# A change to a kernel

A Trainium2 kernel in raw Bass. Each change is traced through the code before it is run; then its result is given, and at the end why.

## The inputs

From the reference program:

~~~python
D_MODEL = 1024
BATCH = 1
SEQ = 1024
DEPTH = 1
CHUNK = 64
S5_WIDTH = 512
S5_GROUP = 16
S5_GROUPS = S5_WIDTH // S5_GROUP
S5_STATE = 64
CONV_WIDTH = 512
CONV_K = 3
ATTN_HEADS = 8
HEAD_DIM = 64
ATTN_WIDTH = ATTN_HEADS * HEAD_DIM
Q_BLOCK = 128
N_BRANCH = 3
MIX_WIDTH = S5_WIDTH + CONV_WIDTH + ATTN_WIDTH
D_FF = 4 * D_MODEL
IN_WIDTH = S5_WIDTH + 3 * CONV_WIDTH + 3 * ATTN_WIDTH + ATTN_HEADS + N_BRANCH * D_MODEL
EPS = 1e-6
NEG_INF = -1e30
N_HEADS = 4
MIX_W = N_HEADS * HEAD_DIM
N_BRANCH_2 = 4
ATT_LEFT_CHUNKS = 8
ATT_BAND = (ATT_LEFT_CHUNKS + 1) * CHUNK
REL_MAX = 256
REL_SIZE = REL_MAX + CHUNK
NEG_BIG = -1e30
HG_BLOCK = 16
LOG_FLOOR = 1e-30
GM_BLOCK = 128
GM_GROUPS = N_HEADS
GM_GROUP_W = MIX_W // GM_GROUPS
CONV_W = 4
LRU_C = 8.0
FFN_HIDDEN = ((8 * D_MODEL // 3 + 255) // 256) * 256
IN_SIZES = [MIX_W] * 11 + [N_BRANCH_2 * D_MODEL]
IN_COLS = sum(IN_SIZES)
_first_inputs = second_inputs
_narrow_inputs = second_inputs
def setup_inputs(seed=0):
    out = dict(first_inputs(seed))
    for name, value in second_inputs(seed + 1).items():
        if name != "x":
            out[name + "_2"] = value
    return out
def setup_inputs(seed=0):
    import zlib
    import numpy as np
    out = dict(_drawn_inputs(seed))
    spreads = {}
    factors = {'b_gate': 8.0,
     's5_a_re': 8.0,
     's5_b_re': 3.307,
     's5_b_im': 3.329,
     's5_c_re': 3.293,
     's5_c_im': 3.295}
    for name, (base, spread) in spreads.items():
        noise = np.random.default_rng([zlib.crc32(name.encode()), seed]).standard_normal(out[name].shape)
        drawn = base * np.exp(spread * noise) if base else spread * noise
        out[name] = __import__('jax').numpy.asarray(drawn.astype(out[name].dtype))
    for name, factor in factors.items():
        out[name] = (out[name] * factor).astype(out[name].dtype)
    return out
~~~

## The kernel

This version passes the check below. Parts that the changes do not touch are left out, as marked.

~~~python
# ... lines 1 to 3 stand in the diff
import concourse.bass as bass
from concourse import mybir
from concourse.alu_op_type import AluOpType as ALU
P = 128
L = 1024
D = 1024
KT = D // P
HALF = 512
HD = 64
EPS = 1e-6
S5_G, S5_P, S5_H = 32, 64, 16
PAIRS = S5_G // 2
T = 8
CH = L // T
FOX_HEADS = 8
FF1 = 4096
BAND_HEADS = 4
LEFT = 512
BAND = LEFT + P
# ... lines 23 to 30 left out
AX = mybir.AxisListType
U_, X_, B_, C_, Q_, K_, V_, F_, GATE1 = 0, 4, 8, 12, 16, 20, 24, 28, 29
N1 = 53
AQ, AK, AV, BQ, BF, BI, BG, CU, CV, DX, DG, GATE2 = 0, 2, 4, 6, 8, 10, 12, 14, 16, 18, 20, 22
# ... lines 35 to 45 left out
COUNTERS = []
class Lane:
    def __init__(self, engine, sem, start):
        self.engine, self.sem = engine, sem
        self.n = start
        self.here = self.per = 0
# ... lines 52 to 54 left out
    def after(self, *marks):
        for m in marks:
            if m is not None:
                self.engine.wait_ge(m[0], m[1])
        return self.engine
    def then(self, *marks):
        return self.after((self.sem, self.n), *marks)
    def mark(self, instruction):
        instruction.then_inc(self.sem, self.unit)
        self.n = self.n + self.unit
        self.here += self.unit
        return (self.sem, self.n)
    def last(self):
        return (self.sem, self.n)
    def turn_ago(self, mark):
        return (self.sem, mark[1] - self.per)
class Count(Lane):
    def __init__(self, sem, unit=16):
        self.sem, self.unit = sem, unit
        COUNTERS.append(self)
        self.n = self.here = self.per = 0
@contextmanager
def loop(nc, turns, per):
    start = {c: c.n for c in per}
    fixed = {c: c.n for c in COUNTERS if c not in per}
    with nc.Fori(0, turns) as i:
# ... lines 81 to 83 left out
        assert all(c.here == per[c] for c in per), [(c.sem.name, c.here) for c in per]
        assert all(c.n is fixed[c] for c in fixed), [c.sem.name for c in fixed if c.n is not fixed[c]]
# ... lines 86 to 91 left out
def _build(nc, ctx, t, out):
    def sb(at, name, shape, dt=F32, line=LINE):
        fill = -(-(-nc.sbuf_base // 32) * 32) % line // 4
        if 4 * math.prod(shape[1:]) >= line and fill:
            at.enter_context(nc.sbuf_tensor(name + "_fill", [P, fill], F32))
        return at.enter_context(nc.sbuf_tensor(name, shape, dt))
    def sem(name):
        return ctx.enter_context(nc.semaphore(name))
    def scratch(name, shape):
        return nc.dram_tensor(name, shape, F32, kind="Internal").ap()
    proj1, proj2 = scratch("proj1", (N1, P, L)), scratch("proj2", (N2, P, L))
    mixed1 = scratch("mixed1", (12, P, L))
    mixed2 = scratch("mixed2", (8, P, L))
    x0, x1, x2, x3 = (scratch(n, (KT, P, L)) for n in ("x0", "x1", "x2", "x3"))
    fox_cum = scratch("fox_cum", (FOX_HEADS, L))
    fox_log = scratch("fox_log", (P, L * FOX_HEADS // P))
    s5_u = scratch("s5_u", (4 * P, T, CH))
    V = Lane(nc.vector, sem("vector"), 1024)
    A = Lane(nc.scalar, sem("scalar"), 1024)
    G = Lane(nc.gpsimd, sem("gpsimd"), 1024)
    PE = Lane(nc.tensor, sem("tensor"), 1024)
    load = Count(sem("load"))
    store = Count(sem("store"))
    loads = [Count(sem(f"load{n}")) for n in range(2)]
    stores = [Count(sem(f"store{n}")) for n in range(2)]
    outs = [Count(sem(f"out{n}")) for n in range(2)]
    x_in_sem = [Count(sem(f"x_in{n}")) for n in range(KT)]
    u_in = [Count(sem(f"u_in{n}")) for n in range(4)]
    s5_in = Count(sem("s5_in"))
    dl_in = Count(sem("dl_in"))
# ... lines 122 to 128 stand in the diff
    SP = nc.sync
    background = []
    class Woven:
        def __init__(self, tiles, n_tiles, points):
            self.tiles, self.n_tiles, self.points = tiles, n_tiles, points
            self.done = self.passed = 0
            self.base, self.ahead, self.aim = 0, 0.0, n_tiles
        def __enter__(self):
            background.append(self)
            return self
        def point(self, n):
            self.passed += n
            self.upto(self.base + int((self.aim - self.base) * min(self.passed, self.points) / self.points))
        def again(self, points, kept=0):
            self.base, self.passed, self.points, self.aim = self.done, 0, points, self.n_tiles - kept
        def beside(self, us):
            self.ahead += us / TILE_US
            whole = int(self.ahead)
            self.ahead -= whole
            self.upto(self.done + whole)
        def whole(self):
            self.upto(self.done + (1 - self.done) % KT)
        def upto(self, n):
            while self.done < min(n, self.n_tiles):
                next(self.tiles)
# ... lines 154 to 160 left out
    def point(n=1):
        for b in background:
            b.point(n)
# ... lines 164 to 172 left out
    ident = sb(ctx, "ident", [P, P])
    causal = sb(ctx, "causal", [P, P])
# ... lines 175 to 179 left out
    wide = ctx.enter_context(nc.psum_tensor("wide", [P, L], F32))
    bank = [ctx.enter_context(nc.psum_tensor(f"bank{i}", [P, HALF], F32)) for i in (6, 7)]
# ... lines 182 to 185 left out
        at = VEC[name][0]
# ... lines 187 to 189 left out
    G.mark(G.then().affine_select(out=ident[:], in_=ident[:], compare_op=ALU.not_equal, fill=1.0, base=0,
                                  pattern=[[-1, P]], channel_multiplier=1))
    G.mark(G.then().memset(causal[:], 0.0))
    G.mark(G.then().affine_select(out=causal[:], in_=causal[:], compare_op=ALU.is_ge, fill=-1e30, base=0,
                                  pattern=[[-1, P]], channel_multiplier=1))
# ... lines 195 to 197 left out
    s_split = sem("split")
# ... lines 199 to 202 left out
    def split_unit(b, slot, fills, pieces=1):
        nc.scalar.wait_ge(s_raw[slot], 16 * fills)
        nc.scalar.wait_ge(s_mm, b + 1)
        nc.scalar.copy(whi[:, slot, :], raw[:, slot, :]).then_inc(s_whi, 1)
        nc.gpsimd.wait_ge(s_whi, b + 3)
        n = KT * P // pieces
        for at in range(0, KT * P, n):
# ... lines 210 to 212 left out
    def fetch_unit(b, slot):
        if not (isinstance(b, int) and b < 2):
            SP.wait_ge(s_split, b + 1)
        SP.dma_start(raw[:, slot, :], t["stream"][b]).then_inc(s_raw[slot], 16)
# ... lines 217 to 221 left out
    def products(i, base, per_turn, n_out, tiles, rhs, evict, ahead=False):
        packed = n_out * tiles == 8 * per_turn
        for o in range(n_out):
            at = (used["blocks"] + o) % 2
            reads, out_pair = pair_read[at], pair[at]
            for k in range(tiles):
                n = o * tiles + k if packed else 8 * o + k
                w, slot = n % 8, (base + n // 8) % 2
# ... lines 230 to 252 left out
    def stage(turns, per_turn, n_out, tiles, rhs, evict, per=None, ahead=False):
# ... lines 254 to 270 left out
    pair_read = [Count(sem(f"pair_read{n}"), 1) for n in range(2)]
# ... lines 272 to 291 left out
    def spread_inv_sqrt(rstd, scale, mark, g=1, rows=False, between=None):
# ... lines 293 to 316 left out
        def __init__(self, tiles, rhs, split=False, final=False):
# ... lines 318 to 322 left out
        def tile(self, o, h, k):
            b = self.base + o
            slot, half = b % 2, slice(h * HALF, (h + 1) * HALF)
            reads, out = pair_read[self.pairs[o]], pair[self.pairs[o]][:, half]
            if not self.begun:
                self.begun = True
                if not self.split:
                    split_unit(b + 1, 1 - slot, (b + 1) // 2 + 1, 4 if b else 1)
                if not self.final:
                    fetch_unit(b + 3, 1 - slot)
            if k == 0 and h == 0:
                nc.tensor.wait_ge(s_split, b + 3)
                nc.tensor.wait_ge(reads.sem, reads.n)
            hi, lo = self.rhs(o, k)
            w_hi, w_lo = (x[:, slot, k * P:(k + 1) * P] for x in (whi, wlo))
            for n_pass, (wt, a) in enumerate(((w_hi, hi), (w_hi, lo), (w_lo, hi))):
                last = nc.tensor.matmul(out, wt, a[:, half], start=k == 0 and n_pass == 0,
                                        stop=k == self.tiles - 1 and n_pass == 2)
            if k == self.tiles - 1:
                if h == 0:
                    self.ready[o, h] = PE.mark(last)
                else:
                    last.then_inc(s_mm, 1)
                    self.ready[o, h] = (s_mm, b + 3)
                    if o == 0 and not self.final:
                        split_unit(b + 2, slot, b // 2 + 2, 4)
                        fetch_unit(b + 4, slot)
# ... lines 350 to 359 left out
    def half_root(n, ps, scale, mark, rows=None):
# ... lines 361 to 377 left out
    def bridge(tail, tail_evict, y, squares, x, x_ready, sq, gain, out_dram, next_gain, head=None, head_evict=None,
               last_square=None):
        halves = [slice(h * HALF, (h + 1) * HALF) for h in range(2)]
# ... lines 381 to 397 left out
        added, split, done = {}, {}, {0: [], 1: []}
        lag = (2, KT)
        def add(h, k):
            yk, half = y[:, k, halves[h]], halves[h]
            if not next_gain:
                scaled = V.mark(V.after(y_scale[h], x_ready[k]).scalar_tensor_tensor(yk, yk, col(gain, k), bank[h][:],
                                                                                     ALU.mult, ALU.mult))
                if k in (0, 2, 4, 6):
                    added[h, k] = G.mark(G.after(scaled, x_ready[k]).tensor_tensor(yk, yk, x(k)[:, half], ALU.add))
                else:
                    added[h, k] = V.mark(V.then().tensor_tensor(yk, yk, x(k)[:, half], ALU.add))
                SP.wait_ge(*added[h, k])
                stores[k % 2].mark(SP.dma_start(out_dram[k][:, half], yk))
                return
            V.mark(V.after(y_scale[h]).tensor_tensor(yk, yk, bank[h][:], ALU.mult))
            added[h, k] = V.mark(V.then(x_ready[k]).scalar_tensor_tensor(yk, yk, col(gain, k), x(k)[:, half],
                                                                        ALU.mult, ALU.add))
            if h:
                SP.wait_ge(*added[1, k])
                stores[k % 2].mark(SP.dma_start(out_dram[k], y[:, k, :]))
        def step(h, k):
# ... lines 419 to 428 left out
            free = (done[h][k - 2],) if k > 1 else (done[0][-1], summed) if h else ()
            a = A.mark(A.after(*free).activation(sq(h, k % 2), yk, ACT.Square))
            PE.after(split[h, k])
            head.tile(0, h, k)
            if k >= lag[h]:
                head.tile(1, h, k - lag[h])
# ... lines 435 to 449 left out
        if next_gain:
            for k in range(KT - lag[0], KT):
                head.tile(1, 0, k)
# ... lines 453 to 461 left out
        if next_gain:
            for k in range(KT - lag[1], KT):
                head.tile(1, 1, k)
# ... lines 465 to 477 left out
    def to_dram(dst, row, buf, n=2):
        def evict(i, o, psum, ready, read):
            slot = o % 2
            stored = outs[slot].last()
            done = read(V.after(ready, stored).tensor_tensor(buf[:, slot, :], psum[:], rs[:], ALU.mult))
# ... lines 483 to 496 left out
    def transposes(dst, src, n, width, src_mark, rows=P, free=None, between=None, after=None):
        done = free
        for j0 in range(0, n, 4):
            m = min(4, n - j0)
            if between:
                between()
            PE.after(src_mark, done)
            for j in range(m):
                dst_j = bank[0][:, j * width:(j + 1) * width]
                if rows == P:
                    last = nc.tensor.transpose(dst_j, src(j0 + j), ident[:])
                else:
                    last = nc.tensor.matmul(dst_j, src(j0 + j), ident[0:rows, 0:rows], start=True, stop=True)
            ready = PE.mark(last)
            done = A.mark(A.after(ready).copy(dst[:, j0:j0 + m, :], bank[0][:, 0:m * width]
                                              .rearrange("p (j n) -> p j n", j=m)))
            if after:
                after()
        return done
    def short_conv(at, stored):
        xin, gb, gc = (sb(at, "cv" + n, [P, L]) for n in "xbc")
        y = gc
        convolved = []
        def fetch(i):
            for row in (X_, B_, C_):
                SP.wait_ge(*stored[row + i])
            if i:
                SP.wait_ge(*convolved[i - 1])
                SP.wait_ge(*stores[1].last())
            for buf, row in ((xin, X_), (gb, B_), (gc, C_)):
                loads[0].mark(SP.dma_start(buf[:], proj1[i + row]))
        def tile(i):
            arrived = loads[0].last()
# ... lines 530 to 700 stand in the diff
            G.mark(G.then().memset(edge[0:64, LEFT + 64:], -1e30))
# ... lines 702 to 719 stand in the diff
            bb = sb(keep, "s5_b", [P, 4, PAIRS, S5_H])
            cc = sb(keep, "s5_c", [P, 2, PAIRS, S5_H])
            dg = sb(keep, "s5_dg", [S5_H, S5_G])
            pw = sb(keep, "s5_pw", [P, 2, PAIRS, T + 1])
            tm = sb(keep, "s5_tm", [P, 16, PAIRS])
            row = sb(keep, "s5_row", [P, 2, CH])
# ... lines 726 to 729 left out
            lre, dt, ang, turn, mag, cos, sin = r[0:7]
# ... lines 731 to 733 left out
            def ts(o, x, s1, op, s2=None, op2=None):
                if op2 is None:
# ... lines 736 to 739 left out
            def cmul(ore, oim, xre, xim, yre, yim, t0, t1):
                yield tt(t0, xre, yre, ALU.mult)
                yield tt(t1, xim, yim, ALU.mult)
                yield tt(ore, t0, t1, ALU.subtract)
                yield tt(t0, xre, yim, ALU.mult)
                yield tt(t1, xim, yre, ALU.mult)
# ... lines 746 to 810 left out
            with ExitStack() as at:
# ... lines 812 to 814 left out
                arrived = [x_in_sem[k].mark((nc.scalar if k < 4 else SP).dma_start(x[:, k, :], x_in[k])) for k in range(KT)]
# ... lines 816 to 818 left out
                halves = [slice(h * HALF, (h + 1) * HALF) for h in range(2)]
# ... lines 820 to 825 left out
                for k in range(KT):
                    g = col("g_pre_mix", k)
                    a = A.mark(A.after(arrived[k]).activation(act_hi[:, k, :], x[:, k, :], ACT.Copy, scale=g))
                    split = V.mark(V.after(a).scalar_tensor_tensor(act_lo[:, k, :], x[:, k, :], g,
# ... lines 830 to 893 left out
            def chunks(n):
                SP.wait_ge(*stored[U_ + n])
# ... lines 896 to 996 left out
            copied = [None, None]
# ... lines 998 to 1025 left out
            SP.wait_ge(*stored[F_])
# ... lines 1027 to 1112 left out
    def hgrn_constants(at):
        masks = sb(at, "hg_mask", [P, LEVELS, P // 2])
        reset = sb(at, "hg_reset", [P, L])
        heads = sb(at, "hg_heads", [P, P])
        lb = sb(at, "hg_lb", [P, 3, 2])
        def beside(head):
            if head == 2:
                x, oml, tmp = lb[:, 0, :], lb[:, 1, :], lb[:, 2, :]
                logits = vec[:, VEC["lb"][0]:VEC["lb"][0] + 2]
                v = V.mark(nc.vector.tensor_tensor(x, logits, logits, ALU.subtract))
                a = A.mark(A.after(v).activation(x, x, ACT.Exp))
                V.mark(V.after(a).reciprocal(tmp, x))
                V.mark(V.then().tensor_tensor(tmp, tmp, x, ALU.mult))
                V.mark(V.then().tensor_tensor(x, tmp, tmp, ALU.subtract))
                V.mark(V.then().tensor_scalar(oml, x, -1.0, 1.0, ALU.mult, ALU.add))
            for n in range(max(0, 3 * head - 3), min(3 * head, LEVELS)):
                w = P >> (n + 1)
                m = masks[:, n, :].rearrange("p (a w) -> p a w", w=w)
                G.mark(G.then().memset(masks[:, n, :], 1.0))
                G.mark(G.then().affine_select(out=m, in_=m, compare_op=ALU.is_ge, fill=0.0, base=0,
                                              pattern=[[-2 * w, P // (2 * w)], [0, w]], channel_multiplier=1))
                G.mark(G.then().affine_select(out=m, in_=m, compare_op=ALU.is_ge, fill=0.0, base=w - 1,
                                              pattern=[[2 * w, P // (2 * w)], [0, w]], channel_multiplier=-1))
            if head == 3:
                G.mark(G.then().memset(reset[:], 1.0))
                G.mark(G.then().memset(reset[:].rearrange("p (a b) -> p a b", b=P)[:, :, 0:1], 0.0))
                G.mark(G.then().memset(heads[:], 0.0))
# ... lines 1140 to 1145 stand in the diff
        masks, reset, heads, lb = constants
        band_read, band_out = [V.last(), A.last(), PE.last(), *(s.last() for s in bias_load)], stores[0].last()
        with ExitStack() as at:
            sets = [[sb(at, f"hg_{n}0", [P, L]) for n in ("q", "v", "g", "k", "b")]]
            f, e, qd, o = (sb(at, "hg_" + n, [P, L]) for n in ("f", "e", "qd", "o"))
            t0, t1, part = sb(at, "hg_t0", [P, 2, NT, 2, P // 2]), sb(at, "hg_t1", [P, 2, L]), sb(at, "hg_pt", [P, 2, HALF])
            sc, vt = sb(at, "hg_sc", [P, NT, 2, P]), sb(at, "hg_vt", [P, 2, NT, P])
            sets.append([sb(at, f"hg_{n}1", [P, L]) for n in ("q", "v", "g", "k", "b")])
            st = sb(at, "hg_st", [P, NT + 1, P])
            dec = sb(at, "hg_dec", [P, NT])
# ... lines 1156 to 1158 left out
            kt, kd = t1[:, 0, :].rearrange("p (n m) -> p n m", n=NT), t1[:, 1, :]
            banks = ((wide[:, 0:HALF], wide[:, HALF:L]), (bank[0][:], bank[1][:]))
            bank_read = [[band_read[0], band_read[0]], [band_read[0], band_read[0]]]
            G.mark(G.then().memset(st[:], 0.0))
# ... lines 1163 to 1165 left out
            def fetch(i):
                if i:
                    SP.wait_ge(*band_out)
                for buf, row in zip((f, *sets[i][0:4]), (BF, BQ, BI, BG)):
                    SP.wait_ge(*stored[row + i])
                    hg_in[i].mark(SP.dma_start(buf[:], proj2[row + i]))
# ... lines 1172 to 1194 left out
            def levels(i):
# ... lines 1196 to 1206 left out
                def factors(n, exps):
                    w, sl = P >> (n + 1), n % 2
                    q4, k4, e4, t4 = (split_at(x, n) for x in (q[:], kf[:], e[:], t1[:, sl, :]))
                    V.then(exps, zeroed, done.get((n - 2, 1)))
                    for h in range(2):
                        rows = slice(h * HD, (h + 1) * HD)
# ... lines 1213 to 1216 left out
                def scores(n):
                    sl = n % 2
                    for j in range(2):
                        PE.after(factored[n], bank_read[sl][j])
                        for m in range(4):
                            x = 4 * j + m
                            last = nc.tensor.matmul(banks[sl][j][:, m * P:(m + 1) * P], t1[:, sl, x * P:(x + 1) * P],
                                                    t0[:, sl, x, :, :].rearrange("p h n -> p (h n)"), start=True, stop=True)
                        done[n, j] = PE.mark(last)
                def masked(n):
                    w = P >> (n + 1)
                    for h in range(2):
                        mask = masks[:, n, :].unsqueeze(1).to_broadcast([P, NT, P // 2])
# ... lines 1230 to 1236 left out
                exps = exponents(0)
                own = V.mark(V.then(stored_o).tensor_tensor(o[:], q[:], kf[:], ALU.mult))
                factors(0, exps)
                point(4)
                for n in range(LEVELS):
                    scores(n)
                    if n + 1 < LEVELS:
                        exps = exponents(n + 1)
# ... lines 1245 to 1271 left out
            def state(i, exps):
# ... lines 1273 to 1338 left out
    def gmlp_lru(ops, stored, freed):
# ... lines 1340 to 1342 left out
        for row in range(CU, GATE2):
            SP.wait_ge(*stored[row])
# ... lines 1345 to 1351 left out
        NT = L // P
        u, v = sb(at, "gm_u", [P, 2, L]), sb(at, "gm_v", [P, 2, L])
        rstd = sb(at, "gm_r", [P, L])
        vt = sb(at, "gm_vt", [P, 2, NT, P])
# ... lines 1356 to 1408 left out
        for mark in freed:
# ... lines 1410 to 1421 left out
        convolved, read = [], None
# ... lines 1423 to 1489 left out
    def merge(ops, proj, gate_row, branches, gate_bias, gates, m, parts, stored, rows_stored, late_splits):
        tiles = 12 // branches if branches == 3 else 2
        n_out = KT * branches
        fetched, opened = {}, {}
# ... lines 1494 to 1507 left out
        def evict(i, o, psum, ready, read):
# ... lines 1509 to 1512 left out
            if br == 0:
                done = read(V.then(ready, opened[o]).tensor_tensor(m, g, psum[:], ALU.mult))
            else:
                free = (G.sem, G.n - (branches == 4 and br > 1))
                done = read(V.then(ready, opened[o], free).tensor_tensor(part, g, psum[:], ALU.mult))
# ... lines 1518 to 1538 left out
    mixed_in = [Count(sem(f"mixed_in{n}")) for n in range(12)]
    gate_in = [Count(sem(f"gate_in{n}")) for n in range(4)]
# ... lines 1541 to 1567 left out
        stage(3, 2, 2, KT, rhs, evict, per={A: 2, G: 2}, ahead=True)
        last_square = []
        bridge(TwoBlocks(KT, act_rhs, split=True), tail_evict, y, squares, lambda k: late.hl[:, k, :].bitcast(F32), x_ready,
               late.square_row, gain, out_dram, next_gain, TwoBlocks(KT, act_rhs), head_evict, last_square)
    def first_hidden(late, gated):
# ... lines 1573 to 1588 left out
        free = ()
        return swiglu if gated else relu2
    def mlp(late, x_dram, gain, out_dram, next_gain, groups, gated, head_evict=None):
# ... lines 1592 to 1611 left out
        for n, tiles in enumerate(groups):
# ... lines 1613 to 1624 left out
            def evict(i, o, psum, ready, read, n=n, final=final):
# ... lines 1626 to 1628 left out
                else:
                    done = read(V.after(ready).tensor_tensor(dst, dst, psum[:], ALU.add))
# ... lines 1631 to 1643 left out
            stage(3 if final else 4, 2, 2, tiles, hidden_rhs, evict, per={A: 2, G: 2} if final else None,
                  ahead=final)
# ... lines 1646 to 1662 left out
    with ExitStack() as at:
        buf = sb(at, "p1", [P, 2, L])
        rows = [F_] + [U_ + n for n in range(4)] + [Q_ + n for n in range(12)]
        rows += [row + n for n in range(4) for row in (X_, B_, C_)] + [GATE1 + n for n in range(24)]
        rows = rows[3:]
        n = len(rows)
        stored = {}
# ... lines 1670 to 1676 left out
        def evict_u(n, slot, psum, ready, read):
            v = read(V.after(ready, outs[slot].last()).tensor_tensor(
                buf[:, slot, :].rearrange("p (j m) -> p j m", j=T), psum[:].rearrange("p (m j) -> p j m", j=T),
                rs[:].rearrange("p (m j) -> p j m", j=T), ALU.mult))
            SP.wait_ge(*v)
            outs[slot].mark(SP.dma_start(s5_u.rearrange("(n p) j m -> n p (j m)", p=P)[n], buf[:, slot, :]))
        def evict_row(o, half, psum, ready, read):
            v = read(V.after(ready).tensor_tensor(buf[:, o, half], psum, rs[:, half], ALU.mult))
            if half.start:
                SP.wait_ge(*v)
                outs[o].mark(SP.dma_start(proj1[F_], buf[:, o, :]))
        def evict_u_half(o, half, psum, ready, read):
            m = slice(half.start // T, half.stop // T)
            v = read(V.after(ready).tensor_tensor(buf[:, o, :].rearrange("p (j m) -> p j m", j=T)[:, :, m],
                                                  psum.rearrange("p (m j) -> p j m", j=T),
# ... lines 1692 to 1695 left out
        def evict_third(staged, ready):
            v = V.mark(V.after(ready).tensor_tensor(staged.rearrange("p (j m) -> p j m", j=T),
                                                    wide[:].rearrange("p (m j) -> p j m", j=T),
                                                    rs[:].rearrange("p (m j) -> p j m", j=T), ALU.mult))
            SP.wait_ge(*v)
            return store.mark(SP.dma_start(s5_u.rearrange("(n p) j m -> n p (j m)", p=P)[1], staged))
        first_two = TwoBlocks(KT, act_rhs)
# ... lines 1703 to 1709 stand in the diff
            w.upto(w.done + 1)
            weighed, normalised, mixed_out = PE.last(), V.last(), stores[0].last()
            for r in range(12):
                ops.load(r, mixed1[r], into=8 + r if r < 4 else None, *{0: (weighed, A.last(), stores[1].last()), 9: (normalised, mixed_out)}.get(r, ()))
            gates = [gates1[:, 0, :], gates1[:, 1, :], buf[:, 0, :]]
            for r in range(4):
# ... lines 1716 to 1718 left out
            merging = merge(ops, proj1, GATE1, 3, "b_gate", gates, buf[:, 1, :], [rs[:], rs[:]],
                            [(stored[GATE1 + 8 * br], outs[0].last()) for br in range(3)],
                            lambda: [s.last() for s in outs], {0: (8, 12)})
            next(merging)
            ops.split(4, 8)
        advance(n, n)
        next(merging)
    with ExitStack() as at:
# ... lines 1727 to 1729 left out
        mlp(late, x1, "g_post_mlp", x2, "norm_mix_pre", (8, 8, 8, 8), False, first_rows(proj2, AQ, late.x))
        barrier()
    with ExitStack() as at:
        buf = sb(at, "p2", [P, 2, L])
        stored = {row: outs[row - AQ].last() for row in (AQ, AQ + 1)}
        rows = [AK, AV, AK + 1, AV + 1, *range(BQ, N2)]
        def evict(i, o, psum, ready, read):
            to_dram(proj2, rows[o] - o, buf)(i, o, psum, ready, read)
            stored[rows[o]] = outs[o % 2].last()
        with Woven(products(0, used["units"], 52, 52, KT, act_rhs, evict), 52 * KT, 1) as w:
# ... lines 1740 to 1746 stand in the diff
            ops = Operands(at, 8, "m2")
            w.again(84)
            gmlp_lru(ops, stored, freed)
            gates2 = sb(at, "m2g", [P, 4, L])
            merging = merge(ops, proj2, GATE2, 4, None, [gates2[:, n, :] for n in range(4)], buf[:, 0, :], [rs[:], buf[:, 1, :]],
                            [(V.last(), A.last()), (), (), [s.last() for s in outs]], lambda: [s.last() for s in outs], {})
            next(merging)
        advance(52, 52)
        next(merging)
# ... lines 1756 to 1768 left out
def _stream(x):
# ... lines 1770 to 1774 left out
    parts = [_tiles(f), w[U_:U_ + 1], w[U_ + 2:X_], w[Q_:F_], *conv, _tiles(w_in[:, n_f + FOX_HEADS:])]
# ... lines 1776 to 1790 left out
    tiles = np.concatenate([p.reshape(-1, P, P) for p in parts] + [np.zeros((8, P, P), np.float32)])
    return _units(tiles)
def _lay_out(x):
    def cols(v):
        return v.reshape(-1, P).T
    pairs = lambda v: v.reshape(PAIRS, P).T
# ... lines 1797 to 1845 left out
~~~

## The check

Each version is built for the chip and then run in the instruction-level simulator with its race detector on. The run must end, and the outputs must be finite and agree with the reference within bounds. A version can fail by a data race, a semaphore race, a deadlock, NaN or inf, wrong values, a read of memory that it has not written, or a refusal by the build. The simulator fills memory that was never written with NaN and refuses most reads of bytes that still belong to an earlier tile.

## Change 1, to the kernel above

~~~diff
--- before.py
+++ after.py
@@ -1,3 +1,4 @@
+import itertools
 import math
 from contextlib import ExitStack, contextmanager
 import numpy as np
@@ -122,7 +123,8 @@
     lru_in = Count(sem("lru_in"))
     hg_in = [Count(sem(f"hg_in{n}")) for n in range(2)]
     glu_in = [Count(sem(f"glu_in{n}")) for n in range(2)]
-    qk_in = Count(sem("qk_in"))
+    qk_in = [Count(sem(f"qk_in{n}")) for n in range(2)]
+    own_in = [Count(sem(f"own_in{n}")) for n in range(2)]
     v_in = Count(sem("v_in"))
     x0_out = Count(sem("x0_out"))
     bias_load = [Count(sem(f"bias{n}")) for n in range(2)]
@@ -530,171 +532,201 @@
             def w(tap):
                 return vec[:, bass.ds(i + (VEC["conv_w"][0] + tap * 4), 1)]
             V.mark(V.after(arrived).tensor_tensor(xin[:], gc[:], xin[:], ALU.mult))
+            yield
             V.mark(V.then().tensor_scalar(y[:], xin[:], w(2), None, ALU.mult))
             for back in (1, 2):
+                yield
                 V.mark(V.then().scalar_tensor_tensor(y[:, back:], xin[:, :L - back], w(2 - back), y[:, back:],
                                                      ALU.mult, ALU.add))
+            yield
             v = V.mark(V.then().tensor_tensor(y[:], y[:], gb[:], ALU.mult))
             convolved.append(v)
             SP.wait_ge(*v)
             stores[1].mark(SP.dma_start(mixed1[i + 4], y[:]))
+            yield
         def beside(head):
             if 2 <= head < 6:
-                tile(head - 2)
+                yield from tile(head - 2)
             if 1 <= head < 5:
                 fetch(head - 1)
         return beside
-    def attention(heads, tiles, src, rows, stored, mixed, row0, head_bias, add_bias, name, beside=None, first_queue=nc.sync):
+    def attention(pairs, tiles, src, rows, stored, mixed, row0, head_bias, name, beside, first_queue=nc.sync):
         entered, settled = [x.last() for x in (V, A, G, PE, load, store, *loads)], [x.last() for x in stores]
         for engine in (nc.vector, nc.scalar, nc.gpsimd, nc.sync):
             for m in entered:
                 engine.wait_ge(*m)
         NT = L // P
-        halves = src.rearrange("b (h p) n -> (b h) p n", h=2)
         with ExitStack() as at:
-            raw_qk, raw_v = sb(at, name + "x", [P, 2, L]), sb(at, name + "v", [P, L])
-            qh, ql, ks = (sb(at, name + n, [P, 2, L], F32R) for n in ("qh", "ql", "ks"))
-            vt = sb(at, name + "vt", [P, 2, NT, P])
-            bias, bias_in, bias_fixed = head_bias(at)
-            keys = [(k1 - k0) // P for q0, k0, k1 in tiles]
-            s, pe = sb(at, name + "s", [P, 3, L]), sb(at, name + "pe", [P, sum(keys), P])
-            pt, o, st = sb(at, name + "pt", [P, NT, P]), sb(at, name + "o", [P, L]), sb(at, name + "st", [P, 3, 2])
-            arrived, bias_ready, split, scores, biased, values_in, weighed = {}, {}, {}, {}, {}, {}, {}
-            v_read = {}
-            def fetch(h):
-                queue = SP if h else first_queue
-                if h:
-                    SP.wait_ge(*split[h - 1])
+            qk, raw_v = sb(at, name + "x", [P, 2, 2, L]), sb(at, name + "v", [P, L])
+            vt = sb(at, name + "vt", [P, NT, P])
+            bias_first, bias_ahead, add_bias = head_bias(at)
+            s, pt = sb(at, name + "s", [P, 2, 2, L]), sb(at, name + "pt", [P, 2, NT, P])
+            o, st = sb(at, name + "o", [P, L]), sb(at, name + "st", [P, 2, 2, 2])
+            arrived, scored, v_read, copied, turned, weighed, out_in = {}, {}, {}, {}, {}, {}, {}
+            state = {"bank": None, "o_read": None, "scores_read": None}
+            def fetch(i):
+                queue = SP if i else first_queue
                 for n in range(3):
-                    queue.wait_ge(*stored[rows[n] + h // 2])
+                    queue.wait_ge(*stored[rows[n] + i])
+                if i > 1:
+                    SP.wait_ge(*scored[i - 2])
                 for n in range(2):
-                    for half in range(2):
-                        arrived[h] = qk_in.mark(queue.dma_start(raw_qk[half * HD:(half + 1) * HD, n, :],
-                                                             halves[h + 2 * rows[n]]))
-                if h % 2 == 0:
-                    if h:
-                        SP.wait_ge(*v_read[h - 2])
-                    v_in.mark(queue.dma_start(raw_v[:], src[h // 2 + rows[2]]))
-                if h > 1:
-                    SP.wait_ge(*biased[h - 2])
-                bias_in(h)
-            def prepare(h):
-                sl = h % 2
-                a_q = A.mark(A.after(arrived[h], scores.get(h - 2)).copy(qh[:, sl, :], raw_qk[:, 0, :]))
-                a_k = A.mark(nc.scalar.copy(ks[:, sl, :], raw_qk[:, 1, :]))
-                V.mark(V.after(a_q).tensor_tensor(ql[:, sl, :], raw_qk[:, 0, :], qh[:, sl, :].bitcast(F32), ALU.subtract))
-                split[h] = V.mark(V.after(a_k).tensor_tensor(ks[HD:P, sl, :], raw_qk[HD:P, 1, :],
-                                                             ks[HD:P, sl, :].bitcast(F32), ALU.subtract))
-                bias_ready[h] = bias_fixed(h)
-            def values(h, copied):
-                slot = h // 2 % 2
+                    arrived[i] = qk_in[i % 2].mark(queue.dma_start(qk[:, i % 2, n, :], src[i + rows[n]]))
+                if i:
+                    SP.wait_ge(*v_read[i - 1])
+                v_in.mark(queue.dma_start(raw_v[:], src[i + rows[2]]))
+            def values(i):
                 for j0 in (0, 4):
-                    PE.after(v_in.last(), copied, *(() if h else entered))
-                    for j in range(4):
-                        last = nc.tensor.transpose(bank[0][:, j * P:(j + 1) * P], raw_v[:, (j0 + j) * P:(j0 + j + 1) * P],
+                    PE.after(v_in.last(), state["bank"], *(() if i else entered))
+                    for j in range(j0, j0 + 4):
+                        last = nc.tensor.transpose(bank[0][:, (j - j0) * P:(j - j0 + 1) * P], raw_v[:, j * P:(j + 1) * P],
                                                    ident[:])
-                    ready = PE.mark(last)
-                    v_read[h] = ready
-                    copied = A.mark(A.after(ready, weighed.get(h - 3)).copy(
-                        vt[:, slot, j0:j0 + 4, :], bank[0][:].rearrange("p (j n) -> p j n", j=4)))
-                    if j0 == 0:
-                        point()
-                values_in[h] = values_in[h + 1] = copied
-                return copied
-            pv_done, turned, state = {}, [], {"copied": None, "o_read": None, "scores_read": None}
-            def scaled(t, h, n, k0, nk, e):
-                sum_, w = st[:, t % 3, 1:2], nk * P
-                v = V.mark(V.after(e).reciprocal(sum_, sum_))
-                return A.mark(A.after(v).activation(s[:, t % 3, 0:w], s[:, t % 3, 0:w], ACT.Copy, scale=sum_))
-            def turn(t, h, n, k0, nk, e):
-                few, even = nk <= 4, pe[:, sum(keys[:n]):sum(keys[:n + 1]), :]
-                point((1.5 if few else 1) + (2 if n == 0 else 0))
-                if t == 0:
-                    PE.after(*settled)
-                state["copied"] = transposes(pt[:, 0:nk, :] if h % 2 else even, lambda j: s[:, t % 3, j * P:(j + 1) * P], nk, P,
-                                             e, free=state["copied"], after=lambda: point(1.5 if few else 1))
-                turned.append(state["copied"])
-                if h % 2 == 0:
+                    v_read[i] = PE.mark(last)
+                    copied[i] = state["bank"] = A.mark(A.after(v_read[i], weighed.get(i - 1)).copy(
+                        vt[:, j0:j0 + 4, :], bank[0][:].rearrange("p (j n) -> p j n", j=4)))
                     point(0.5)
-                    return
-                PE.after(state["copied"], values_in[h], state["o_read"])
+            def scores(i, n, c):
+                q0, k0, k1 = tiles[n]
+                w = min(HALF, k1 - k0 - c)
+                PE.after(arrived[i], state["scores_read"])
+                for x in range(2):
+                    head = slice(x * HD, (x + 1) * HD)
+                    last = nc.tensor.matmul(wide[:, x * HALF:x * HALF + w], qk[head, i % 2, 0, q0:q0 + P],
+                                            qk[head, i % 2, 1, k0 + c:k0 + c + w], start=True, stop=True)
+                scored[i] = ready = PE.mark(last)
+                for x in range(2):
+                    state["scores_read"] = add_bias(i, n, x, c, c + w, s[:, t % 2, x, :], wide[:, x * HALF:x * HALF + w],
+                                                    V.after(ready, turned.get(t - 2), *(settled if t < 2 else ())))
+            def turn(t, x, j0, m, ready):
+                PE.after(ready[x], state["bank"], *(settled if t == 0 else ()))
+                for j in range(m):
+                    last = nc.tensor.transpose(bank[0][:, j * P:(j + 1) * P], s[:, t % 2, x, (j0 + j) * P:(j0 + j + 1) * P],
+                                               ident[:])
+                turned[t] = PE.mark(last)
+                state["bank"] = A.mark(A.after(turned[t]).copy(
+                    pt[:, x, j0:j0 + m, :], bank[0][:, 0:m * P].rearrange("p (j n) -> p j n", j=m)))
+            def weigh(i, n):
+                q0, k0, k1 = tiles[n]
+                nk = (k1 - k0) // P
+                PE.after(state["bank"], copied[i], state["o_read"])
                 for j in range(nk):
-                    for x, p in enumerate((even, pt)):
-                        mine = slice(x * HD, (x + 1) * HD)
-                        last = nc.tensor.matmul(bank[1][mine, n % 4 * P:(n % 4 + 1) * P], vt[:, h // 2 % 2, k0 // P + j, mine],
-                                                p[:, j, :], start=j == 0, stop=j == nk - 1)
-                pv_done[t] = weighed[h] = PE.mark(last)
-            def gather(t, h, n):
-                if h % 2 == 0 or n % 4 != 3:
-                    return
-                state["o_read"] = V.mark(V.after(pv_done[t], out_in.get(h // 2 - 1)).tensor_copy(
-                    o[:, n // 4 * HALF:(n // 4 + 1) * HALF], bank[1][:]))
+                    for x in range(2):
+                        head = slice(x * HD, (x + 1) * HD)
+                        last = nc.tensor.matmul(bank[1][head, n % 4 * P:(n % 4 + 1) * P], vt[:, k0 // P + j, head],
+                                                pt[:, x, j, :], start=j == 0, stop=j == nk - 1)
+                weighed[i] = PE.mark(last)
+            def gather(i, n):
+                if n % 4 == 3:
+                    state["o_read"] = V.mark(V.after(weighed[i], out_in.get(i - 1)).tensor_copy(
+                        o[:, n // 4 * HALF:(n // 4 + 1) * HALF], bank[1][:]))
                 if n == NT - 1:
                     SP.wait_ge(*V.last())
-                    out_in[h // 2] = stores[0].mark(SP.dma_start(mixed[h // 2 + row0], o[:]))
-            out_in = {}
+                    out_in[i] = stores[0].mark(SP.dma_start(mixed[i + row0], o[:]))
+            def groups(n):
+                q0, k0, k1 = tiles[n]
+                nk = (k1 - k0) // P
+                return [(x, j0, min(4, nk - j0)) for x in range(2) for j0 in range(0, nk, 4)]
             fetch(0)
+            bias_first()
             point(5)
-            prepare(0)
-            point(2)
-            state["copied"] = values(0, None)
-            exped, ready_p = None, None
-            for t, (h, n) in enumerate((h, n) for h in range(heads) for n in range(NT)):
+            before, ready = None, None
+            for t, (i, n) in enumerate((i, n) for i in range(pairs) for n in range(NT)):
                 q0, k0, k1 = tiles[n]
-                w, sl = k1 - k0, t % 3
+                w, total = k1 - k0, 8 if k1 - k0 > HALF else 6
                 if n == 0:
-                    if h + 1 < heads:
-                        fetch(h + 1)
-                    if beside:
-                        beside(h)
-                PE.after(split[h], state["scores_read"])
-                for c in range(0, w, HALF):
-                    e = min(w, c + HALF)
-                    for q in (qh, ql):
-                        last = nc.tensor.matmul(wide[:, c:e], q[:, h % 2, q0:q0 + P], ks[:, h % 2, k0 + c:k0 + e],
-                                                start=q is qh, stop=q is ql)
-                scores[h] = ready = PE.mark(last)
-                if t == 0:
-                    point(3)
-                if ready_p:
-                    turn(*ready_p)
-                drained = ready_p
-                if exped:
-                    ready_p = (*exped[:-1], scaled(*exped))
-                sc = s[:, sl, 0:w]
-                V.after(ready, bias_ready[h], turned[t - 3] if t > 2 else None, *(settled if t == 2 else ()))
-                state["scores_read"] = add_bias(sc, wide[:, 0:w], bias[:, h % 2, :], q0, k0, k1)
-                biased[h] = V.last()
-                V.mark(V.then().reduce_max(st[:, sl, 0:1], sc, AX.X))
-                x = V.mark(V.then().tensor_scalar(st[:, sl, 0:1], st[:, sl, 0:1], -1.0, None, ALU.mult))
-                if drained:
-                    gather(*drained[0:3])
-                x = A.mark(A.after(x).activation(sc, sc, ACT.Exp, bias=st[:, sl, 0:1], accum_out=st[:, sl, 1:2]))
-                exped = (t, h, n, k0, w // P, x)
-                if n == 4 and h + 1 < heads:
-                    prepare(h + 1)
-                if n == 6 and h % 2 and h + 1 < heads:
-                    state["copied"] = values(h + 1, state["copied"])
-            turn(*ready_p)
-            gather(*ready_p[0:3])
-            ready_p = (*exped[:-1], scaled(*exped))
-            point(1)
-            turn(*ready_p)
-            gather(*ready_p[0:3])
+                    aside = itertools.chain(beside(2 * i), beside(2 * i + 1))
+                scores(i, n, 0)
+                parts = groups(before[1]) if before else [None, None]
+                exps = {}
+                for g, part in enumerate(parts):
+                    if part:
+                        turn(t - 1, *part, ready)
+                    if g == 1 and w > HALF:
+                        scores(i, n, HALF)
+                    if g == len(parts) - 2 or (g == 0 and len(parts) == 2):
+                        if len(parts) == 2 and w > HALF:
+                            scores(i, n, HALF)
+                        for x in range(2):
+                            sc, sm = s[:, t % 2, x, 0:w], st[:, t % 2, x, 0:1]
+                            V.mark(V.then().reduce_max(sm, sc, AX.X))
+                            exps[x] = V.mark(V.then().tensor_scalar(sm, sm, -1.0, None, ALU.mult))
+                        exps[0] = A.mark(A.after(exps[0]).activation(s[:, t % 2, 0, 0:w], s[:, t % 2, 0, 0:w], ACT.Exp,
+                                                                     bias=st[:, t % 2, 0, 0:1],
+                                                                     accum_out=st[:, t % 2, 0, 1:2]))
+                        next(aside, None)
+                    point(total / len(parts))
+                if before:
+                    weigh(*before)
+                if n == 0:
+                    values(i)
+                exps[1] = A.mark(A.after(exps[1]).activation(s[:, t % 2, 1, 0:w], s[:, t % 2, 1, 0:w], ACT.Exp,
+                                                             bias=st[:, t % 2, 1, 0:1], accum_out=st[:, t % 2, 1, 1:2]))
+                ready = []
+                for x in range(2):
+                    sm = st[:, t % 2, x, 1:2]
+                    v = V.mark(V.after(exps[x]).reciprocal(sm, sm))
+                    ready.append(A.mark(A.after(v).activation(s[:, t % 2, x, 0:w], s[:, t % 2, x, 0:w], ACT.Copy, scale=sm)))
+                if before:
+                    gather(*before)
+                next(aside, None)
+                bias_ahead(i, n)
+                if n == 2 and i + 1 < pairs:
+                    fetch(i + 1)
+                before = i, n
+            for part in groups(before[1]):
+                turn(t, *part, ready)
+                point(2)
+            weigh(*before)
+            gather(*before)
     def fox(stored):
+        NT, pairs = L // P, FOX_HEADS // 2
         def head_bias(at):
-            cb = sb(at, "fx_cb", [P, 2, L])
-            def fetched(h):
-                bias_load[h % 2].mark(SP.dma_start(cb[:, h % 2, :], fox_cum[h].partition_broadcast(P)))
-            return cb, fetched, lambda h: bias_load[h % 2].last()
-        def add_bias(sc, psum, cb, q0, k0, k1):
-            v = V.mark(nc.vector.scalar_tensor_tensor(sc, psum, HD ** -0.5, cb[:, k0:k1], ALU.mult, ALU.subtract))
-            V.mark(V.then().tensor_tensor(sc[:, k1 - k0 - P:], sc[:, k1 - k0 - P:], causal[:], ALU.add))
-            return v
+            cb, own = sb(at, "fx_cb", [P, 2, L]), sb(at, "fx_own", [P, 2, L])
+            read, masked, here, edge = {}, {}, {}, slice((NT - 1) * P, L)
+            def rows(i):
+                for x in range(2):
+                    here[i] = bias_load[i % 2].mark(SP.dma_start(cb[:, x, :], fox_cum[2 * i + x].partition_broadcast(P)))
+            def own_rows(i, part, cols):
+                for x in range(2):
+                    here[i, part] = own_in[part].mark(SP.dma_start(
+                        own[:, x, cols], fox_cum[2 * i + x, cols].partition_broadcast(P)))
+            def mask(i, n):
+                block = slice(n * P, (n + 1) * P)
+                for x in range(2):
+                    masked[i, n, x] = G.mark(G.after(here[i, n // (NT - 1)]).tensor_tensor(
+                        own[:, x, block], own[:, x, block], causal[:], ALU.subtract))
+            def first():
+                own_rows(0, 0, slice(0, (NT - 1) * P))
+                own_rows(0, 1, edge)
+                rows(0)
+                mask(0, 0)
+            def ahead(i, n):
+                if n == 0 and i:
+                    SP.wait_ge(*read[i - 1, NT - 1, 1])
+                    own_rows(i, 1, edge)
+                    rows(i)
+                if n < NT - 1:
+                    mask(i, n + 1)
+                elif i + 1 < pairs:
+                    SP.wait_ge(*read[i, NT - 2, 1])
+                    own_rows(i + 1, 0, slice(0, (NT - 1) * P))
+                    mask(i + 1, 0)
+            def add(i, n, x, c, e, sc, psum, vector):
+                left, q0 = min(e, n * P), n * P
+                if left > c:
+                    v = V.mark(V.after(here[i]).scalar_tensor_tensor(sc[:, c:left], psum[:, 0:left - c], HD ** -0.5,
+                                                                     cb[:, x, c:left], ALU.mult, ALU.subtract))
+                if e > q0:
+                    v = V.mark(V.after(masked[i, n, x]).scalar_tensor_tensor(
+                        sc[:, q0:e], psum[:, q0 - c:e - c], HD ** -0.5, own[:, x, q0:e], ALU.mult, ALU.subtract))
+                read[i, n, x] = v
+                return v
+            return first, ahead, add
         with ExitStack() as at:
-            attention(FOX_HEADS, [(n * P, 0, (n + 1) * P) for n in range(8)], proj1, (Q_, K_, V_), stored, mixed1, 8,
-                      head_bias, add_bias, "fox", short_conv(at, stored), nc.scalar)
+            attention(pairs, [(n * P, 0, (n + 1) * P) for n in range(8)], proj1, (Q_, K_, V_), stored, mixed1, 8,
+                      head_bias, "fox", short_conv(at, stored), nc.scalar)
     def band(beside, stored):
+        pairs = BAND_HEADS // 2
         with ExitStack() as outer:
             edge = sb(outer, "bd_edge", [P, BAND])
             G.mark(G.then().memset(edge[:], 0.0))
@@ -702,18 +734,26 @@
             edged = G.mark(G.then().memset(edge[64:P, 0:64], -1e30))
             G.then()
             def head_bias(at):
-                rel = sb(at, "bd_rel", [P, 2, BAND])
-                def fetched(h):
-                    bias_load[h % 2].mark(SP.dma_start(rel[:, h % 2, :], t["rel"][h]))
-                def fixed(h):
-                    return V.mark(V.after(bias_load[h % 2].last(), edged).tensor_tensor(rel[:, h % 2, :], rel[:, h % 2, :],
-                                                                                        edge[:], ALU.add))
-                return rel, fetched, fixed
-            def add_bias(sc, psum, rel, q0, k0, k1):
-                off = k0 - (q0 - LEFT)
-                return V.mark(nc.vector.scalar_tensor_tensor(sc, psum, HD ** -0.5, rel[:, off:], ALU.mult, ALU.add))
-            attention(BAND_HEADS, [(n * P, max(0, n * P - LEFT), (n + 1) * P) for n in range(8)], proj2,
-                      (AQ, AK, AV), stored, mixed2, 0, head_bias, add_bias, "band", beside)
+                rel = sb(at, "bd_rel", [P, 2, 2, BAND])
+                here, whole = {}, {}
+                def edges(i):
+                    whole[i] = V.mark(V.after(here[i], edged).tensor_tensor(
+                        rel[:, i, :, :], rel[:, i, :, :], edge[:].unsqueeze(1).to_broadcast([P, 2, BAND]), ALU.add))
+                def first():
+                    for i in range(pairs):
+                        for x in range(2):
+                            here[i] = bias_load[i].mark(SP.dma_start(rel[:, i, x, :], t["rel"][2 * i + x]))
+                    edges(0)
+                def ahead(i, n):
+                    if n == 5 and i + 1 < pairs:
+                        edges(i + 1)
+                def add(i, n, x, c, e, sc, psum, vector):
+                    off = max(0, LEFT - n * P) + c
+                    return V.mark(V.after(whole[i]).scalar_tensor_tensor(
+                        sc[:, c:e], psum, HD ** -0.5, rel[:, i, x, off:off + e - c], ALU.mult, ALU.add))
+                return first, ahead, add
+            attention(pairs, [(n * P, max(0, n * P - LEFT), (n + 1) * P) for n in range(8)], proj2,
+                      (AQ, AK, AV), stored, mixed2, 0, head_bias, "band", beside)
     def s5(first_two, first_evicts, w, stored):
         RE, IM = 0, 1
         with ExitStack() as keep:
@@ -1140,6 +1180,7 @@
                 G.mark(G.then().memset(heads[0:HD, 0:HD], 1.0))
                 G.mark(G.then().memset(heads[HD:P, HD:P], 1.0))
                 G.then()
+            yield
         return (masks, reset, heads, lb), beside
     def hgrn(constants, stored):
         NT = L // P
@@ -1703,7 +1744,7 @@
         with Woven(products(0, used["units"], n, n, KT, act_rhs, evict), n * KT, 1) as w:
             s5(first_two, (evict_row, evict_u_half, evict_third), w, stored)
             w.upto(14 * KT + 1)
-            w.again(FOX_HEADS * 28 + 11, 2 * KT)
+            w.again(FOX_HEADS // 2 * 57 + 13, 2 * KT)
             fox(stored)
             ops = Operands(at, 12, "m1")
             gates1 = sb(at, "m1g", [P, 2, L])
@@ -1740,7 +1781,7 @@
             with ExitStack() as early:
                 hgrn_const, constants_beside = hgrn_constants(early)
                 w.upto(2 * KT + 1)
-                w.again(BAND_HEADS * 28 + 12, 32 * KT)
+                w.again(BAND_HEADS // 2 * 57 + 13, 32 * KT)
                 band(constants_beside, stored)
                 w.again(152, 12 * KT)
                 freed = hgrn(hgrn_const, stored)
~~~

### Trace

1. The hunks, in order.
   - `itertools` is imported.
   - `qk_in` becomes two counters and `own_in` adds two, so three more semaphores.
   - `short_conv`'s `tile` becomes a generator.
   - `attention` is rewritten per head pair. Buffers: `qk` [P,2,2,L], `raw_v`, `vt` [P,NT,P], `s` and `pt` per head, `o`, `st`. PSUM: `wide` as one bank per head, `bank[0]` for transposes, `bank[1]` for outputs.
   - `fox` gets `cb` and `own` rows, with the mask folded in by GpSimd.
   - `band` gets `rel` [P,2,2,BAND].
   - `hgrn_constants`' `beside` gains a `yield`.
   - The two `w.again` counts change.

2. Space. Old fox attention buffers: 8+4+24+8+8+12+18+4+4 = 90 KiB. New: qk 16, raw_v 4, vt 4, cb 8, own 8, s 16, pt 8, o 4 = 68 KiB. It shrinks, so this closes.

3. `short_conv`. Each tile yields 5 times. For i=1, `chain(beside(2), beside(3))` gives 10 yields, and the loop makes 2 calls per step, 16 per pair. Call 6 finishes tile 0, runs `fetch(1)` and starts tile 1; call 11 runs `fetch(2)`. Could `arrived = loads[0].last()` be read too early? It is evaluated when tile(i) starts, after `fetch(i)`. Each step uses `V.then()`, which waits for the newest Vector mark even with attention work between. Closed. For the `hgrn` constants, 4 heads with one yield each fit in the calls.

4. Loads. `fetch(i)` is called at n == 2 of pair i-1. It waits `scored[i - 2]` for the qk slot and `v_read[i - 1]`, set at n == 0 of that pair. `values(i)` comes after `weigh(*before)`, so `weighed.get(i - 1)` covers the last read of `vt`. Closed.

5. Score matmuls. Contraction rows are 0:64 and 64:128, two row tiles. Do they write one PSUM bank, which the Trainium skill's PSUM page says software must prevent? Outputs start at `x * HALF`: 512 fp32 is one 2 KiB bank, so they use different banks. Vector waits for `ready`, and the next matmul waits `scores_read`. Closed.

6. `weigh`. Both heads start groups in `bank[1]` with `start=j == 0`. By the PSUM page the clear covers the bank times the quadrants written. Head 0 writes partitions 0-63 and head 1 64-127, so neither clears the other. `o_read` guards reuse. Closed.

7. Fox `add`. n=0: left 0, only `own[:,0:128]`. n=3, c=0, e=512: cb 0:384, own 384:512. n=4, c=0: left 512, no own part; c=512, e=640: own 512:640 only. n=7, c=512: cb 512:896, own 896:1024. `mask(i, n + 1)` precedes each use. `own_rows(i + 1, 0, ...)` waits `read[i, NT - 2, 1]`, the last reader of blocks 0 to 6; `rows(i)` waits `read[i - 1, NT - 1, 1]`. Score minus (own minus causal) keeps the mask's sign. Closed.

8. The loop's parts. `groups(n)` gives 2 parts for previous n = 0..3 (nk at most 4) and 4 parts for n = 4..7.
   - t=0: parts `[None, None]`, w=128. At g=0 come the maxima and exp of head 0. No second half.
   - n=5: previous n=4, nk=5, 4 parts. At g=1 `scores(i, n, HALF)`; at g=2 the maxima, with `len(parts) == 2` false. One second half, before the maxima.
   - n=0 of the next pair: 4 parts, w=128, no second half.
   - n=4: previous n=3, nk=4, 2 parts, w=640. At g=0 the second condition holds, and `if len(parts) == 2 and w > HALF: scores(i, n, HALF)` runs, then the maxima, then exp of `s[:, 0, 0, 0:640]` on Scalar (t=4, t%2=0). At g=1, is the first condition restricted to 4 parts? `if g == 1 and w > HALF: scores(i, n, HALF)` has no such term. The second half is scored and written a second time.

9. Follow the duplicate at t=4 (pair 0 of fox). The second `scores` call makes PE rewrite columns 0:128 of both halves of `wide` after `scores_read`, which is safe. Then Vector writes `s[:, 0, x, 512:640]` through `add_bias`, waiting for `ready` (PE), `turned.get(2)` and `masked[0, 4, x]` (GpSimd). The exp of head 0 was issued on Scalar at g=0 and reads and writes columns 0:640 in place. Which wait puts the Vector write after it?
   - `turned[2]` is a PE mark older than that exp.
   - The g=1 turn waits `state["bank"]`, the Scalar copy from the g=0 turn, issued before the exp. The g=1 copy comes after the exp, but the second `scores` waits only `arrived[i]` and `state["scores_read"]`, so PE does not carry it.
   - `point(4)` between them may bring background work that waits on Scalar through a weight split. That depends on unit boundaries and left-out lines, so it may cover head 0 on one step.

10. Head 1 does not depend on that. Its exp is issued after all parts: `A.after(exps[1])`, where `exps[1]` is the Vector mark of the negated maximum made at g=0. The duplicate's Vector writes to `s[:, 0, 1, 512:640]` take later Vector counts, so this wait does not cover them. On Scalar, between that mark and the exp comes the g=1 copy, which waits `turned[t - 1]`, marked before the duplicate's matmuls. `weigh` adds no Scalar wait, and `values` runs only at n == 0. The closing `point` could bring an incidental wait, but no printed line of attention orders the pair. So Scalar reads and writes these columns while Vector may still be writing them. The same happens at t = 12, 20, 28 in fox and again in band at t = 4, 12, since w is 640 at n=4 there too.

11. If timing had hidden the overlap, head 0's last 128 columns would still hold raw scores after its exp whenever the Vector write lands last, giving wrong weights. That is second to the unordered access.

12. Remaining places. `settled` stores: the early writes (qk, raw_v, vt, bias) end about 40 KiB into the fox attention buffers, short of the 52 KiB that the old code's early writes already reached before `settled`. `s` waits for it at t < 2, `pt` follows a PE wait at turn 0, and `o` and `st` follow on Vector. `st` slots are reused after the reciprocal waited for the exp. Band's `edges(1)` at n == 5 precedes pair 1. Every printed wait names a mark already issued, so no deadlock cycle appears.

13. Ranking. The duplicate `scores` at n=4 comes first, in fox at t=4, with Vector writing `s` against Scalar's in-place exp of both heads. With the race detector on, a data race is the expected first report; wrong values come next, and the build has no visible objection.

Verdict before the run: it fails with a data race (chance of passing: 4 in 100).

### Result

The version failed with a data race.

~~~text
RaceCondition: Single-core race (core 0)
WRITE(foxs) without proper synchronization with prior op WRITE(foxs) which is Activation instruction #121, but this WRITE is only synchronized with Activation instructions through #120.
Prior Instruction I-2988 : ACT Activation wait:S[vector]>=1283 out=[dt.float32@foxs_set:[[4096, 128], [1, 640]], dt.float32@foxst_set+1:[[8, 128], [1, 1]]] in=[dt.float32@foxs_set:[[4096, 128], [1, 640]], dt.float32@foxst_set:[[8, 128], [1, 1]], 1, 0] func=ActivationFunctionType.Exp  update:S[scalar]++1
Current Instruction I-3042 : DVE TensorScalarPtr wait:S[gpsimd]>=1040 out=[dt.float32@foxs_set+512:[[4096, 128], [1, 128]]] in=[dt.float32@wide_set:[[1024, 128], [1, 128]], 0.125, dt.float32@fx_own_set+512:[[2048, 128], [1, 128]]] op0=AluOpType.mult reverse0=False op1=AluOpType.subtract reverse1=False apply_transpose=False is_tensor_scalar_addr=False is_scalar_tensor_tensor=True is_tensor_tensor_scan=False negate_second_output=False  update:S[vector]++1
  Fil
~~~

## Trying a fix

Steps 8 and 9 found this. I-3042 is the duplicate's head 0 write at foxs_set+512; I-2988, Activation #121, is the exp over 640 columns, and synchronization reaches only #120. The g == 1 call must exclude two-part steps. This also mends step 10's head 1, and band.

~~~diff
--- before.py
+++ after.py
@@ -642,5 +642,5 @@
                     if part:
                         turn(t - 1, *part, ready)
-                    if g == 1 and w > HALF:
+                    if g == 1 and len(parts) > 2 and w > HALF:
                         scores(i, n, HALF)
                     if g == len(parts) - 2 or (g == 0 and len(parts) == 2):
~~~

At n == 4 the second half is now scored once, at g == 0, before the maxima and the exp; at n = 5 to 7 the g == 1 call stays, ahead of the maxima at g == 2. Calls to point and next(aside, None) keep their number, and no buffer changes size. What may still show is a fault that the early stop hid: the loads of Operands after fox reuse the moved o buffer, and their left-out addresses cannot be checked. Chance of passing: 85 in 100.

The patched version passed the check.

By the changed line each second half is scored once, before the maxima, and the check then reports no fault; the patched version was not run on a chip. The patch cures the fault and gives up nothing the change set out to do. "The g == 1 call must exclude two-part steps" is too strong: the inner call could go instead, with the maxima moved to g = 1 when w exceeds `HALF`. The forecast's worry about `Operands` guessed at left-out lines. Head 1 and band were not tested alone.

## Why change 1 failed

The deciding rule comes from the message: a write must be ordered, by a wait of its own engine or through another engine, after the other engine's latest access to the same bytes. Before the change, each tile's scores were all issued in one loop over `c`, `add_bias` ran once over the whole width, and the exp waited for the negated maximum that followed it, so no scores of that tile were written behind the exp; only the scaling on Scalar, which waits for the reciprocal of the sum, wrote the row after it.

A chip would be harmed. The Trainium skill's overview calls unsynchronised access by independent engines a real hazard. By the code, a Vector write landing after head 0's exp also puts raw scores back over the exponentials, which a mere wait would not mend.

The trace in hindsight. The forecast before the change was run was right. Step 8 decided it by finding the second `scores` call at n=4, and step 9 named the very pair. One sentence is too wide: step 3 says each `short_conv` step uses `V.then()`, but the first multiply uses `V.after(arrived)`; this does no harm, since `fetch` waited for the previous tile before loading those buffers. Step 9 left open whether `point(4)` might bring a covering wait through left-out lines; the result settles that for head 0 at t=4, since coverage reached only #120. Step 10's race on head 1 follows from printed waits apart from the closing `point`, and was not shown by a run, nor was the recurrence at t = 12, 20, 28 and in band. Step 11's raw scores were not shown either.

To carry over. When a tile loop is split into parts whose number comes from the previous tile while the work depends on the current one, tabulate every pair at the size boundary and count how often each piece is issued. Then check that in-place work on another engine comes after the last of them.
